# A change to a kernel

A Trainium2 kernel in raw Bass. Each change is traced through the code before it is run; then its result is given, and at the end why.

## The inputs

From the reference program:

~~~python
D_MODEL = 1024
BATCH = 1
SEQ = 1024
DEPTH = 2
DEC_BATCH = 8
DEC_SEQ = 1
PAST_LEN = 2048
PAGE_SIZE = 128
N_A = (DEPTH + 1) // 2
N_B = DEPTH - N_A
A_HEADS = 4
A_INNER = D_MODEL
A_HDIM = A_INNER // A_HEADS
CONV_W = 4
A_CHUNK = 128
B_GROUPS = ((128, 1), (512, 4), (2048, 16))
N_GROUPS = len(B_GROUPS)
B_HEADS = 4
B_HDIM = D_MODEL // 8
B_WIDTH = B_HEADS * B_HDIM
B_BLOCK = 128
N_MEM = 256
M_HEADS = 4
M_HDIM = D_MODEL // 8
M_WIDTH = M_HEADS * M_HDIM
ROPE_THETA = 10000.0
EPS = 1e-6
A_IN = 3 * A_INNER + 2 * M_WIDTH
B_IN = N_GROUPS * B_WIDTH + B_WIDTH + 2 * M_WIDTH
KV_B = N_GROUPS * 2 * B_WIDTH
kernel_name = 'yoco_mlstm_dilated_attn_step'
~~~

The reference program's inputs, by name, type and shape:

~~~text
x_prompt: float32 [1, 1024, 1024]
x_sample: float32 [8, 1, 1024]
mem_prompt: float32 [1, 256, 1024]
state_conv: float32 [1, 8, 3, 1024]
state_C: float32 [1, 8, 4, 256, 256]
state_n: float32 [1, 8, 4, 256]
state_m: float32 [1, 8, 4]
cache_win0: float32 [8, 128, 2, 4, 128]
cache_win1: float32 [8, 512, 2, 4, 128]
cache_win2: float32 [8, 2048, 2, 4, 128]
cache_mem_kv: float32 [2, 8, 256, 2, 4, 128]
g_pre: float32 [2, 1024]
g_post: float32 [2, 1024]
w_in_a: float32 [1, 1024, 4096]
conv_w_a: float32 [1, 4, 1024]
conv_b_a: float32 [1, 1024]
w_q_a: float32 [1, 4, 256, 256]
w_k_a: float32 [1, 4, 256, 256]
w_v_a: float32 [1, 4, 256, 256]
w_if_a: float32 [1, 3072, 8]
b_if_a: float32 [1, 8]
g_hn_a: float32 [1, 1024]
skip_a: float32 [1, 1024]
w_out_a: float32 [1, 1536, 1024]
g_kv: float32 [1024]
w_kv_b: float32 [1024, 3072]
w_in_b: float32 [1, 1024, 3072]
w_out_b: float32 [1, 1024, 1024]
w_mkv: float32 [2, 1024, 1024]
~~~

## The kernel

This version passes the check below. Parts that the changes do not touch are left out, as marked.

~~~python
import itertools
from contextlib import ExitStack
import concourse.bass as bass
from concourse import mybir
F32 = mybir.dt.float32
BF16 = mybir.dt.bfloat16
ALU = mybir.AluOpType
ACT = mybir.ActivationFunctionType
AX = mybir.AxisListType
P = 128
T = 1024
NS = 8
W = T + NS
SEG = W // 3
D = 1024
KT = D // P
H = 4
HP = H * NS
CH = 128
NCH = T // CH
NMEM = 256
EPS = 1e-6
SCALE = 128 ** -0.5
STRIDES = (1, 4, 16)
NEG = -1e30
ROW_STATE, ROW_CW, ROW_CB, ROW_GPRE, ROW_GPOST, ROW_GHN, ROW_SKIP, ROW_GKV, NROW = 0, 24, 28, 29, 31, 33, 34, 35, 36
C_ID, C_ONE, C_AVG_D, C_AVG_H, C_CAUSAL, C_SEL = 0, 128, 256, 384, 512, 640
# ... lines 28 to 31 left out
        self.sem, self.n = sem, 0
    def up(self, by=1):
        self.n += by
        return self.sem
def build(nc, a, o):
    with ExitStack() as ctx:
# ... lines 38 to 40 left out
        def sig(name):
            if name not in signals:
                signals[name] = Signal(ctx.enter_context(nc.semaphore(name)))
            return signals[name]
        HT = sb("HT", [P, KT * W])
        BIG = sb("BIG", [P, 24 * W])
        WT = 1040
        WK = sb("WK", [P, 8 * WT])
        SLOT = 1536
        NSLOT = 3
        RING = sb("RING", [P, NSLOT * SLOT])
        TRIG = sb("TRIG", [P, 2 * W])
        CST = sb("CST", [P, C_END])
        VEC = sb("VEC", [P, KT, NROW])
        XTRA = sb("XTRA", [P, NCH * 3 * CH])
# ... lines 56 to 60 left out
        PS = ctx.enter_context(nc.psum_tensor("PS", [P, 8, 512], F32))
# ... lines 62 to 69 left out
        merge_d = dram("window_outputs", [T, 3, 520])
        rr_d = dram("mlstm_rows", [NCH, H, 2, CH])
        ident = CST[:, C_ID:C_ID + P]
# ... lines 73 to 96 left out
        COEF = SM[:, 132:132 + 96].rearrange("p (i k) -> p i k", k=3)
# ... lines 98 to 100 left out
        SHARE = SM[:, 552:648].rearrange("p (c g h) -> p c g h", c=8, g=3)
# ... lines 102 to 106 left out
        def tile_of(w, n0, kts=KT):
# ... lines 108 to 155 left out
        PAIRS = []
# ... lines 157 to 160 left out
        for x, first in (("zg", 3), ("qm", 4), ("zm", 5)):
# ... lines 162 to 164 left out
        ITEM = {it["name"]: n for n, it in enumerate(items)}
# ... lines 166 to 217 left out
        def pe_proj(pe, name, rhs, kts=KT, before=None):
# ... lines 219 to 234 left out
        def xt0(kt, lo=0, hi=W):
# ... lines 236 to 357 left out
        step = sig("vector_steps")
# ... lines 359 to 567 left out
        BS = WK[:, 2080:5152].rearrange("p (b h x t) -> p b h x t", b=3, h=H, x=2)
        VA = WK[:, 5152:5672].rearrange("p (b n) -> p b n", b=2)
        KW = WK[:, 5672:6184].rearrange("p (b n) -> p b n", b=2)
        DD = WK[:, 6184:6440].rearrange("p (b n) -> p b n", b=2)
# ... lines 572 to 575 left out
        DEN = SM[:, 392:396].rearrange("p (b x) -> p b x", b=2)
# ... lines 577 to 864 left out
        def pair_act(act, i):
            act.wait_ge(sig("prod_done").sem, i + 1)
            nc.scalar.activation(CTP[:, i % 3, :], CTP[:, i % 3, :], ACT.Copy,
                                 scale=COEF[:, i, 2:3]).then_inc(sig("c_decayed").up(), 1)
# ... lines 869 to 897 left out
                    .then_inc(sig("out_weights_loaded").sem, 16)
# ... lines 899 to 967 left out
        def stage3_dve(dve):
# ... lines 969 to 997 left out
            for h in range(H):
# ... lines 999 to 1017 left out
                nc.vector.tensor_tensor(
                    hq(h).rearrange("p (v w) -> p v w", v=2)[:, :, T:W], t0, t1, ALU.add).then_inc(step.up(), 1)
                dve.wait_ge(step.sem, step.n)
                dve.wait_ge(*read_of(f"o{h}_1"))
                gate = TRIG[:, 0:2 * W] if h == 0 else BIG[:, (h * 6 + 2) * W:(h * 6 + 4) * W]
                nc.vector.tensor_tensor(hq(h), hq(h), gate, ALU.mult).then_inc(step.up(), 1)
                dve.wait_ge(step.sem, step.n)
                nc.vector.tensor_tensor(big(h * 6 + 2), big(h * 6), big(h * 6 + 1),
                                        ALU.add).then_inc(sig("values_summed").up(), 1)
            center(3)
# ... lines 1028 to 1034 stand in the diff
            at = 0
            for what, size in (("scores", nt * HP), ("cols", 4), ("row", nt * P + nt), ("turned", 2 * nt * HP),
                               ("diag", nt * HP), ("qk", nt * HP)):
                m[what] = misc[:, at:at + size]
                at += size
            SMP[name] = dict(nt=nt, base=base, values=None, key=key, value=value, query=query, tiles=tiles, queries=queries,
                             prods=prods, m=m, free=free, new=new, bank=bank, scale=scale, by_tile=by_tile)
# ... lines 1042 to 1050 left out
        def whole_group(name, n):
            return name == "D" and n >= 2 * NS
        def key_buffer(name, n):
            return (len(SMP[name]["tiles"]) + (n - 2 * NS) // 4) if whole_group(name, n) else n % len(SMP[name]["tiles"])
        def key_tile(name, n):
            return LATE_KEYS[:, n - 2 * NS, :] if whole_group(name, n) else SMP[name]["tiles"][key_buffer(name, n)]
# ... lines 1057 to 1063 left out
            return tile_loaded[value_buffer(name, b)].sem, LOADS[name, "value", b]
        def count_loads():
# ... lines 1066 to 1078 left out
            for name in "ADB":
                c = SMP[name]
                for k in range(c["nt"] * NS):
                    buf = query_buffer(name, k)
                    if loads_query(name, k):
                        n[buf] += 16
# ... lines 1085 to 1091 stand in the diff
        def loads_query(name, n):
# ... lines 1093 to 1099 stand in the diff
        def sample_load(sp, name, n):
            c = SMP[name]
            b, t = unit_of(c, n)
            if n == 2 * NS and name == "D":
                sp.wait_ge(sig("rotated").sem, 24)
                for half in range(2):
                    at = slice(4 * half, 4 * half + 4)
                    sp.dma_start(LATE_KEYS[:, at, :], wins[2][at, :, 0, :].rearrange("b p n -> p b n"))\
                        .then_inc(key_loaded(name, n + 4 * half)[0], 16)
            elif not whole_group(name, n):
                nb = len(c["tiles"])
# ... lines 1111 to 1121 left out
                         c["query"](b, t).partition_broadcast(P)).then_inc(query_loaded[buf].sem, 16)
# ... lines 1123 to 1135 left out
                sp.dma_start(value_tiles(name, b)[t], c["value"](b, t)).then_inc(s, 16)
# ... lines 1137 to 1143 left out
                pool.wait_ge(query_loaded[buf].sem, LOADS[name, "query", n])
                if n >= npr:
                    pool.wait_ge(sig("key_sums").sem, u - npr + 1)
                nc.gpsimd.tensor_tensor(c["prods"][n % npr], key_tile(name, n),
                                        c["queries"][buf], ALU.mult).then_inc(sig("key_products").up(), 1)
        def samples_scores_dve(dve, name, units):
            c = SMP[name]
            sc = c["m"]["scores"].rearrange("p (t h b) -> p t h b", t=c["nt"], h=H)
            for n in units:
# ... lines 1153 to 1155 left out
                nc.vector.tensor_reduce(
                    sc[:, t, :, b:b + 1], c["prods"][n % len(c["prods"])].rearrange("p (h d) -> p h d", h=H), AX.X, ALU.add).then_inc(sig("key_sums").up(), 1)
# ... lines 1158 to 1165 left out
        def samples_dve(dve, name):
            c = SMP[name]
            m, nt = c["m"], c["nt"]
            nr = nt * P + (nt if c["new"] else 0)
            row, cols = m["row"][0:HP, 0:nr], m["cols"][0:HP, :]
            _, _, _, read, n_read = small_product(name, "ss")
            dve.wait_ge(read.sem, n_read)
# ... lines 1173 to 1178 stand in the diff
            ins = nc.vector.tensor_scalar(row, row, cols[:, 2:3], None, ALU.mult)
# ... lines 1180 to 1188 stand in the diff
            finish(PS[:, 7, 0:HP])
        def samples_act(act, name):
            c = SMP[name]
            m, nt = c["m"], c["nt"]
            nr = nt * P + (nt if c["new"] else 0)
            row, cols = m["row"][0:HP, 0:nr], m["cols"][0:HP, :]
            s, ready, n_ready, read, _ = small_product(name, "ss")
            act.wait_ge(ready.sem, n_ready)
            nc.scalar.activation(row, PS[0:HP, s, 0:nr], ACT.Copy).then_inc(read.up(), 1)
            act.wait_ge(sig("sample_max").sem, c["order"] + 1)
            nc.scalar.activation(row, row, ACT.Exp, bias=cols[:, 0:1], scale=c["scale"],
                                 accum_out=cols[:, 1:2]).then_inc(sig("sample_exp").up(), 1)
        def samples_turned_act(act, name):
# ... lines 1202 to 1206 left out
            nc.scalar.activation(m["turned"][:, 0:n], PS[:, s, 0:n], ACT.Copy).then_inc(read.up(), 1)
# ... lines 1208 to 1230 left out
                last = nc.tensor.transpose(PS[:, s, t * HP:(t + 1) * HP], m["row"][0:HP, t * P:(t + 1) * P],
                                           ident[0:HP, 0:HP])
            if c["new"]:
                last = nc.tensor.matmul(PS[:, s, nt * HP:2 * nt * HP], ones[0:HP, :], m["diag"][0:HP, :],
                                        start=True, stop=True)
# ... lines 1236 to 1255 left out
        def sample_values_act(act, name, b):
# ... lines 1257 to 1259 left out
            for t in range(1, c["nt"]):
                for h in range(H):
                    x = v[t][:, h * P:(h + 1) * P]
                    at = t * HP + h * NS + b
# ... lines 1264 to 1298 left out
        def memory_samples(name, l, base, order, tiles, queries, prods, q_row, free, bank=None, misc=TRIG[:, 0:1024]):
            kv = a["cache_mem_kv"][l].rearrange("b (t p) x h d -> b t p x (h d)", p=P)
            samples(name, 2, base, key=lambda b, t: kv[b, t, :, 0, :], value=lambda b, t: kv[b, t, :, 1, :],
                    query=lambda b, t: qs_d[q_row].rearrange("(h b) d -> b h d", b=NS)[b],
                    tiles=tiles, queries=queries, prods=prods, misc=misc, free=free, bank=bank)
# ... lines 1304 to 1327 left out
        def memory_keys_pe(pe, g):
            pe.wait_ge(sig("memory_loaded").sem, 16 if g == MEM_A else 32)
            for h in range(H):
                for t in range(2):
                    at = (h % 2) * NMEM + t * P
# ... lines 1333 to 1452 left out
        def step_dve(dve, g, s):
# ... lines 1454 to 1469 left out
            if s >= 2:
                w, i, pair = u - 2, (s - 2) // 2, s % 2
                ps = PS[:, 6 + w % 2, 0:2 * P]
                dve.wait_ge(*count("out_ready", w + 1))
                if g in MEM:
                    m = MEM[g]
                    dst = tiles4(m.q0, m.stride)[:, 2 * pair:2 * pair + 2, i * P:(i + 1) * P]
                    ins = nc.vector.tensor_copy(dst, ps.rearrange("p (h n) -> p h n", h=2))
                else:
# ... lines 1479 to 1482 left out
                    ins = nc.vector.tensor_copy(OUTR[:, i % 2, 2 * P * pair:2 * P * (pair + 1)], ps)
# ... lines 1484 to 1537 left out
        def stage4_act(act):
# ... lines 1539 to 1547 left out
            for x in range(SEG0 + 1):
                for s in steps_a(x):
                    step_act(act, MEM_A, s)
                if x < SEG0:
                    act.wait_ge(sig("projections_done").sem, x + 1)
                    at = x % 3 * SEG
# ... lines 1554 to 1560 left out
            for kt in range(KT, 12):
                act.dma_start(OUT["A"].piece(kt), a["w_out_a"][0][kt * P:(kt + 1) * P, :])\
                    .then_inc(sig("late_weights_loaded").sem, 16)
            act.dma_start(OUT["A"].post, a["g_post"][0].partition_broadcast(P)).then_inc(sig("late_weights_loaded").sem, 16)
            samples_act(act, "A")
            samples_turned_act(act, "A")
        def stage4_dve(dve):
# ... lines 1568 to 1573 left out
                        samples_scores_dve(dve, "A", [u])
            memory_gate_dve(dve, MEM_A)
# ... lines 1576 to 1581 stand in the diff
            for n in range(1, KT):
                dve.wait_ge(sig("squared").sem, KT * NORMS.index(x) + n + 1)
                if n > 1:
                    dve.wait_ge(*squares_added(x, n - 1))
                nc.vector.tensor_tensor(wk(7), wk(7), square_tile(n), ALU.add).then_inc(sig("squares_added").up(), 1)
        BLOCKS = (0, 1, 2, 6, 7, 8, 3, 4, 5)
        BANKS = (0, 2, 4, 0, 2, 6, 4, 0, 6)
        NB = len(BLOCKS)
# ... lines 1590 to 1594 left out
        def rows_of(u):
            return P if u < 8 else NS
        def token_rows(prompt, sample, u):
            return prompt[u * P:(u + 1) * P, :] if u < 8 else sample
        x1_rows = (x1_d[0:T, :], x1_d[T:W, :])
        OUT = {
# ... lines 1601 to 1611 left out
        def nth(x, i):
            return NB * "AB".index(x) + i + 1
        def small(x, i, k):
            return SM[0:rows_of(BLOCKS[i]), 464 + 8 * i + k:465 + 8 * i + k]
        def squares_of(x, i, k):
            return (3 * i if x == "A" else 3 * NB + 2 * i) + k + 1
        def roots_of(x, i, k):
            return (2 * i if x == "A" else 2 * NB + i) + k + 1
# ... lines 1620 to 1627 stand in the diff
            if i >= 2:
                sp.wait_ge(*rows_saved(x, i - 2))
                if x == "A":
                    sp.wait_ge(sig("block_normed").sem, i - 1)
# ... lines 1632 to 1641 stand in the diff
                                            c.piece(kt)[:, half * 512:(half + 1) * 512],
                                            start=(kt == 0), stop=(kt == c.kts - 1))
# ... lines 1644 to 1655 stand in the diff
        def block_turn(pe, x, i):
            if x == "B":
                return
            n = rows_of(BLOCKS[i])
            pe.wait_ge(sig("block_normed").sem, i + 1)
            for kt in range(KT):
                last = nc.tensor.transpose(PS[:, BANKS[i] + kt // 4, (kt % 4) * P:(kt % 4) * P + n],
# ... lines 1663 to 1673 left out
        def columns_turn(pe, x, n, blocks):
            pe.wait_ge(sig("columns_copied").sem, columns_at(x, n))
            for i in blocks:
                lo = (BLOCKS[i] - 6) * P
                rows = rows_of(BLOCKS[i])
# ... lines 1679 to 1684 left out
        def out_pe(pe, x, free0, free1, weights0, weights1):
            c, order = OUT[x], SMP[x]["order"]
            slots = VALUE_SLOTS[x]
            def value(i):
# ... lines 1689 to 1745 left out
        def block_root_act(act, x, i, k, src, bias):
            act.wait_ge(sig("block_squares").sem, squares_of(x, i, 1 + k))
            nc.scalar.activation(small(x, i, 4 + k), src, ACT.Sqrt, bias=bias, scale=1.0 / D)\
                .then_inc(sig("block_root").up(), 1)
        def block_act(act, x, i):
            c, n = OUT[x], rows_of(BLOCKS[i])
# ... lines 1752 to 1761 stand in the diff
        def block_norm_act(act, x, i):
            c, n = OUT[x], rows_of(BLOCKS[i])
            if x == "A":
                act.wait_ge(sig("block_sum").sem, nth(x, i))
                nc.scalar.activation(c.t(i)[0:n], c.x(i)[0:n], ACT.Square, accum_out=small(x, i, 3))\
                    .then_inc(sig("block_squares").up(), 1)
# ... lines 1768 to 1776 left out
        def h_copy_act(act, x, i):
            if x == "A":
                act.wait_ge(sig("block_turned").sem, i + 1)
                nc.scalar.activation(h_rows(i, 0), turned_rows(i, 0), ACT.Copy).then_inc(sig("h_copied_by_act").up(), 1)
# ... lines 1781 to 1784 left out
        def out_act(act, x):
            act.wait_ge(sig("ym_ready").sem, 4 * "AB".index(x) + 4)
# ... lines 1787 to 1802 left out
            h_copy_act(act, x, 5)
            for i in (6, 7):
# ... lines 1805 to 1811 stand in the diff
                .then_inc(sig("block_bias").up(), 1)
            dve.wait_ge(sig("block_root").sem, roots_of(x, i, 0))
            nc.vector.reciprocal(small(x, i, 6), small(x, i, 4)).then_inc(step.up(), 1)
            dve.wait_ge(step.sem, step.n)
            if i == 0:
                dve.wait_ge(*post_loaded(x))
            for half in range(2):
                at = slice(half * 512, (half + 1) * 512)
# ... lines 1820 to 1822 left out
            last.then_inc(sig("block_read").up(), 1)
            dve.wait_ge(sig("block_read").sem, nth(x, i))
            dve.wait_ge(*x_loaded(x, i))
            nc.vector.tensor_tensor(c.x(i)[0:n], c.x(i)[0:n], c.t(i)[0:n], ALU.add).then_inc(sig("block_sum").up(), 1)
        def block_norm_dve(dve, x, i):
            c, n = OUT[x], rows_of(BLOCKS[i])
            if x == "A":
                dve.wait_ge(sig("block_root").sem, roots_of(x, i, 1))
                nc.vector.reciprocal(small(x, i, 7), small(x, i, 5)).then_inc(step.up(), 1)
# ... lines 1832 to 1837 left out
        def out_dve(dve, x, sample_out):
            first, second = (8, 8) if x == "A" else (2, 5)
# ... lines 1840 to 1866 left out
                    h_sum(dve, 0, t)
            block_all_dve(dve, x, 7)
# ... lines 1869 to 1875 stand in the diff
                if i + 2 < NB:
                    load_x(sp, x, i + 2)
# ... lines 1878 to 1884 left out
        def stage5_pe(pe):
            def free0(pe):
                pe.wait_ge(sig("projections_copied").sem, SEG0)
            def free1(pe):
                pe.wait_ge(*count("out_read", unit(MEM_A, 16)))
            out_pe(pe, "A", free0, free1, (sig("out_weights_loaded").sem, 128), (sig("late_weights_loaded").sem, 80))
        def stage5_act(act):
            out_act(act, "A")
        def stage5_pool(pool):
# ... lines 1894 to 1897 left out
            sum_pair(pool, 0)
            scale_pair(pool, 1)
# ... lines 1900 to 1902 left out
        OUTR = WK[:, 7168:8208].rearrange("p (b n) -> p b n", b=2)
# ... lines 1904 to 1910 stand in the diff
        CLASSES = (1, 4, 8)
# ... lines 1912 to 1925 left out
        ORDER = ((A11, B11), (S2, T2), (A12, B21), (S3, T3), (S1, T1), (A22, T4), (S4, B22))
        NPROD = len(ORDER)
        NUNIT = 2 * len(PAIRS)
        SLOTS = NPROD * NUNIT
# ... lines 1930 to 1936 left out
        def pair_raw(p):
            return RING[:, 2048 * (p % 2):2048 * (p % 2 + 1)].rearrange("p (k x n) -> p k x n", k=KT, x=2)
# ... lines 1939 to 1971 left out
        def pair_loaded(p):
            return slot_loaded[p % 2].sem, n_loaded[p % 2] + 16 * (p // 2 + 1)
        def load_pair(sp, p):
            if p >= 2:
                sp.wait_ge(*product_done(2 * p - 3, NPROD - 1))
# ... lines 1977 to 1979 left out
            sp.dma_start(pair_raw(p).rearrange("p k x n -> p k (x n)"),
                         w[:, n0:n0 + 2 * P].rearrange("(k p) n -> p k n", p=P)).then_inc(pair_loaded(p)[0], 16)
        def scale_pair(pool, p):
            pool.wait_ge(*pair_loaded(p))
            raw = pair_raw(p).rearrange("p k x n -> p k (x n)")
            row = PAIRS[p][3]
            for k in (0, 4):
                last = nc.gpsimd.tensor_tensor(raw[:, k:k + 4], raw[:, k:k + 4],
# ... lines 1988 to 1994 stand in the diff
            s4, s4_last = S4_AT[p % 2]
            def then(ins):
                ins.then_inc(sig("pool_steps").up(), 1)
                pool.wait_ge(sig("pool_steps").sem, sig("pool_steps").n)
            nc.gpsimd.tensor_tensor(s3, a11, a21, ALU.subtract)
            then(nc.gpsimd.tensor_tensor(a21, a21, a22, ALU.add))
            then(nc.gpsimd.tensor_tensor(s2, a21, a11, ALU.subtract))
            nc.gpsimd.tensor_tensor(quads(s4), a12[:, 0:3], s2[:, 0:3], ALU.subtract)
            nc.gpsimd.tensor_tensor(s4_last, a12[:, 3], s2[:, 3], ALU.subtract).then_inc(sig("weights_summed").up(), 1)
# ... lines 2004 to 2011 left out
        def product_done(u, j):
            return sig("projections_done").sem, SEG0 + NPROD * u + j + 1
# ... lines 2014 to 2040 left out
            return [n for n in range(3 * NS) if key_slot(n) == x]
# ... lines 2042 to 2051 stand in the diff
            return 2 * P if (a == 0 and i > 0) or (a == 1 and i % 2 == 1) else P
        def mask_of(a, i):
# ... lines 2054 to 2057 left out
        def stat_of(a, s):
            i, pair = s // 2, s % 2
# ... lines 2060 to 2078 left out
        def output_rows(g, i):
            w, rows = block_of(g, i, merge_d.rearrange("(j r) g n -> g r j n", r=CLASSES[g])[g])
            return w[rows]
        def turned_v(g, h, i):
            x, rows = block_of(g, i, [natural(big(v_tile(h), 0, T), CLASSES[g])[:, :, r] for r in range(CLASSES[g])])
            return x[:, rows]
        wins = [a[f"cache_win{g}"].rearrange("b (r d) x h e -> b r d x (h e)", d=STRIDES[g])[:, :, 0]
                for g in range(3)]
        FREE_B = [WK[:, 3072:3584], WK[:, 3584:4096], BIG[:, 23 * W + 24:23 * W + 536], XTRA[:, 2560:3072]]
        LATE_KEYS = BIG[:, RAW * W:RAW * W + 4096].rearrange("p (b n) -> p b n", b=NS)
        LATE_B = [BIG[:, 8 * W + 6144 + 512 * n:8 * W + 6144 + 512 * (n + 1)] for n in range(4)]
# ... lines 2090 to 2096 stand in the diff
                        values=[[WK[:, at:at + 512] for at in (4096, 4608, 5120)],
                                [WK[:, at:at + 512] for at in (5632, 3072, 3584)]])
        memory_samples("B", 1, 40, 2, FREE_B[0:2] + LATE_B[0:2], [FREE_B[2], LATE_B[2]], [FREE_B[3], LATE_B[3]], 1, None, bank=6, misc=MISC_B)
        SMP["B"].update(small=dict(ss=5, sp=6),
                        values=[[WK[:, at:at + 512], WK[:, at + 512:at + 1024]] for at in (4096, 5120, 0, 1024)])
        count_loads()
        def store_rows(sp, g, i):
# ... lines 2104 to 2107 left out
            for x, src in ((0, KN[kn % 2]), (1, VN[:, i, :])):
                sp.dma_start(window_rows(g, i, x), src).then_inc(sig(f"window_rows{kn % 2}_stored").sem, 16)
        def store_outputs(act, g, i):
# ... lines 2111 to 2119 stand in the diff
            sp.dma_start(MASKF[:, 0:M_PAIR], a["c_masks"][:, 0:M_PAIR]).then_inc(sig("layer_b_constants").sem, 16)
            for n in range(2):
# ... lines 2122 to 2124 left out
            for x in range(SLOTS):
# ... lines 2126 to 2136 left out
                if x == SHARES:
                    for i in (6, 7):
                        sp.wait_ge(*out_stored(2, i))
# ... lines 2140 to 2152 stand in the diff
                if x >= B_KEYS:
                    if x == B_KEYS:
# ... lines 2155 to 2162 left out
            sp.wait_ge(sig("key_sums").sem, SMP["B"]["base"] + 2 * NS)
# ... lines 2164 to 2166 left out
            sp.wait_ge(*product_done(NUNIT - 1, NPROD - 1))
            for b in range(4):
                value_load(sp, "B", b)
            sp.wait_ge(sig("ym_ready").sem, 8)
            for i in range(2):
                load_x(sp, "B", i)
            for b in range(4, NS):
                value_load(sp, "B", b)
# ... lines 2175 to 2181 stand in the diff
            kind, pair, gi = kind_of(u), u // 2 % 2, u % 2
            g, d = int(kind[1]), CLASSES[int(kind[1])]
            pool.wait_ge(sig("turned_by_angle").sem, rotated_before(u + 1))
            if kind[0] == "k" and pair == 0 and gi == 0 and g > 0:
# ... lines 2186 to 2196 left out
        def layer_b_pool(pool):
# ... lines 2198 to 2204 left out
            for x in range(SLOTS):
                u, j = x // NPROD - 1, x % NPROD
# ... lines 2207 to 2209 left out
                    nc.gpsimd.tensor_copy(KVS[:, g, 1, :].rearrange("p (h b) -> p h b", h=H),
                                          cols4(v_tile(0), 1, T, W)).then_inc(sig("values_moved").up(), 1)
# ... lines 2212 to 2223 stand in the diff
            if i == 0:
                complete(pe, first_unit(f"v{g}") + 3)
# ... lines 2226 to 2243 left out
        def merged_turn_pe(pe, c):
            pe.wait_ge(sig("merged").sem, c + 1)
            if c >= 2:
                pe.wait_ge(sig("yd_blocks").sem, c - 1)
            elif c == 0:
# ... lines 2249 to 2255 stand in the diff
                block_turn(pe, "A", 8)
            for g, i in turns_at(x):
# ... lines 2258 to 2322 left out
        def layer_b_pe(pe):
# ... lines 2324 to 2328 left out
            for x in range(SLOTS, SLOTS + 4):
                for _ in woven_pe(pe, x):
                    pass
            def free0(pe):
                complete(pe, NUNIT - 1)
# ... lines 2334 to 2341 stand in the diff
                act.wait_ge(*count("out_ready", unit(g - 1, 16)))
            ins = nc.scalar.activation(VN[:, i, :], PS[:, 3 + i % 2, :], ACT.Copy)
            if i in OWN[g]:
# ... lines 2345 to 2347 left out
                ins = nc.scalar.activation(KN[kn % 2], PS[:, 5 + i % 2, :], ACT.Copy)
            ins.then_inc(sig("rows_copied").up(), 1)
        def query_rows_d_act(act, g):
# ... lines 2351 to 2357 left out
            nc.scalar.activation(ROWS_V, PS[0:HP, 7, 2 * P:3 * P], ACT.Copy).then_inc(sig("query_rows_read").up(), 1)
# ... lines 2359 to 2364 left out
        def product_copy_act(act, x):
# ... lines 2366 to 2370 left out
            kind = kind_of(u)
            act.wait_ge(*product_done(u, j))
            if j == 0:
                first = u - first_unit(kind)
# ... lines 2375 to 2377 left out
                elif kind[0] == "v":
                    g = int(kind[1])
                    if g == 0 and first == 2:
                        act.wait_ge(*rows_saved("A", 8))
# ... lines 2382 to 2387 stand in the diff
                        act.wait_ge(sig("values_moved").sem, 3)
                    elif kind == "qm":
                        act.wait_ge(sig("rotated").sem, 24)
                    else:
                        act.wait_ge(*count("scores_ready", unit(2, 16)))
# ... lines 2393 to 2406 stand in the diff
            for x in range(SLOTS + 4):
                product_copy_act(act, x - 1)
                if x == 2:
# ... lines 2410 to 2415 stand in the diff
                    query_rows_d_act(act, g)
                if x == TURN_MKV:
# ... lines 2418 to 2457 left out
            act.dma_start(OUT["B"].post, a["g_post"][1].partition_broadcast(P)).then_inc(sig("late_weights_loaded").sem, 16)
# ... lines 2459 to 2464 left out
        def product_sum_dve(dve, x):
# ... lines 2466 to 2473 left out
            if j == 1:
                dve.wait_ge(*copied(u, 0))
                ins = nc.vector.tensor_tensor(u2, u3, b_bank, ALU.add)
            elif j == 3:
                ins = nc.vector.tensor_tensor(u3, u3, b_bank, ALU.add)
            elif j == 4:
                dve.wait_ge(*summed(u, U3))
                ins = nc.vector.tensor_tensor(big(n2, mid, hi), u3, c_bank, ALU.add)
            elif j == 5:
                dve.wait_ge(*summed(u, U3))
                ins = nc.vector.tensor_tensor(u3, u3, a_bank, ALU.subtract)
            else:
                dve.wait_ge(*summed(u, U2))
                ins = nc.vector.tensor_tensor(u2, u2, c_bank, ALU.add)
# ... lines 2488 to 2504 left out
        def shares_dve(dve):
# ... lines 2506 to 2518 left out
            for g in range(3):
                ins = nc.vector.tensor_tensor(total[:, :, g, :], total[:, :, g, :], SHARE[:, :, g, :], ALU.mult)
# ... lines 2521 to 2523 left out
            do(nc.vector.reciprocal(top, top))
            for g in range(3):
                ins = nc.vector.tensor_tensor(SHARE[:, :, g, :], SHARE[:, :, g, :], top, ALU.mult)
            ins.then_inc(sig("shares_steps").up(), 1)
            dve.wait_ge(sig("shares_steps").sem, 2)
        def merge_dve(dve, c):
# ... lines 2530 to 2536 stand in the diff
                    last.then_inc(step.up(), 1)
                    dve.wait_ge(step.sem, step.n)
            last.then_inc(sig("merged").up(), 1)
        def gate_dve(dve, c):
            dve.wait_ge(sig("merged_turned").sem, c + 1)
# ... lines 2542 to 2546 left out
        def layer_b_dve(dve):
            def do(ins):
                ins.then_inc(step.up(), 1)
                dve.wait_ge(step.sem, step.n)
            def windows_out(ps):
# ... lines 2552 to 2555 left out
                for g in range(3):
                    p_new = m["turned"][:, (3 + g) * HP:(4 + g) * HP]
                    do(nc.vector.tensor_tensor(t, p_new, KVS[:, g, 1, :], ALU.mult))
                    ins = nc.vector.tensor_tensor(y, y, t, ALU.add)
# ... lines 2560 to 2568 left out
            for x in range(SLOTS + 4):
# ... lines 2570 to 2589 left out
                samples_scores_dve(dve, "D", keys_at(x))
                if x == SCORES_D - 1:
# ... lines 2592 to 2597 stand in the diff
                    merge_dve(dve, c)
                for b in values_at(x - 1):
                    sample_values_dve(dve, "D", b)
                if x == QUERY_B - 1:
                    sample_out_dve(dve, "D", windows_out)
                if B_KEYS + 4 <= x < SLOTS and x % 2 == 1:
                    for n in itertools.islice(b_keys, 2):
                        samples_scores_dve(dve, "B", [n])
            memory_gate_dve(dve, MEM_B)
# ... lines 2607 to 2612 stand in the diff
            def _(sp):
                stage0_sp(sp)
# ... lines 2615 to 2624 left out
                for i in (7, 8):
                    sp.wait_ge(*rows_saved("B", i))
# ... lines 2627 to 2675 left out
def constants():
# ... lines 2677 to 2686 left out
    pair = np.where((j <= i) & (i // 64 == j // 64), 0.0, NEG)
# ... lines 2688 to 2690 left out
    half = P // 2
# ... lines 2692 to 2703 left out
    for name, value in [(n, _np.ascontiguousarray(inputs[n])) for n in _INS] + list(constants().items()):
# ... lines 2705 to 2711 left out
~~~

## The check

Each version is built for the chip and then run in the instruction-level simulator with its race detector on. The run must end, and the outputs must be finite and agree with the reference within bounds. A version can fail by a data race, a semaphore race, a deadlock, NaN or inf, wrong values, a read of memory that it has not written, or a refusal by the build. The simulator fills memory that was never written with NaN and refuses most reads of bytes that still belong to an earlier tile.

## Change 1, to the kernel above

~~~diff
--- before.py
+++ after.py
@@ -1028,7 +1028,7 @@
             finish(3)
         SMP = {}
         tile_loaded = [sig(f"tile{n}_loaded") for n in range(4)]
-        query_loaded = [sig(f"query{n}_loaded") for n in range(3)]
+        query_loaded = [sig(f"query{n}_loaded") for n in range(2)]
         def samples(name, nt, base, key, value, query, tiles, queries, prods, misc, free, new=None, bank=None,
                     scale=SCALE, by_tile=False):
             m = {}
@@ -1085,7 +1085,7 @@
                     LOADS[name, "query", k] = n[buf]
         def query_buffer(name, n):
             if name == "D":
-                return (n - 2 * NS) % 3 if whole_group(name, n) else 0
+                return n % 2 if whole_group(name, n) else 0
             return (n // per_query(name)) % len(SMP[name]["queries"])
         def per_query(name):
             return SMP[name]["nt"] if name == "B" else 1
@@ -1093,7 +1093,7 @@
             return n % per_query(name) == 0
         def query_held(name, n):
             if name == "D":
-                return max(2 * NS, n - 2) if whole_group(name, n) else n
+                return max(2 * NS, n - 1) if whole_group(name, n) else n
             return n - (len(SMP[name]["queries"]) - 1) * per_query(name)
         def products_before(name, n):
             return sig("key_products").sem, SMP[name]["base"] + n
@@ -1173,6 +1173,11 @@
             nc.vector.tensor_reduce(cols[:, 0:1], row, AX.X, ALU.max, negate=True).then_inc(step.up(), 1)
             dve.wait_ge(step.sem, step.n)
             nc.vector.tensor_scalar(cols[:, 0:1], cols[:, 0:1], c["scale"], None, ALU.mult).then_inc(sig("sample_max").up(), 1)
+        def samples_probs_dve(dve, name):
+            c = SMP[name]
+            m, nt = c["m"], c["nt"]
+            nr = nt * P + (nt if c["new"] else 0)
+            row, cols = m["row"][0:HP, 0:nr], m["cols"][0:HP, :]
             dve.wait_ge(sig("sample_exp").sem, c["order"] + 1)
             nc.vector.reciprocal(cols[:, 2:3], cols[:, 1:2]).then_inc(step.up(), 1)
             dve.wait_ge(step.sem, step.n)
@@ -1180,9 +1185,9 @@
             if c["new"]:
                 ins.then_inc(step.up(), 1)
                 dve.wait_ge(step.sem, step.n)
-                for t in range(nt):
-                    ins = nc.vector.tensor_scalar(m["diag"][0:HP, t * HP:(t + 1) * HP], ident[0:HP, 0:HP],
-                                                  row[:, nt * P + t:nt * P + t + 1], None, ALU.mult)
+                ins = nc.vector.tensor_tensor(m["diag"][0:HP, :].rearrange("p (t n) -> p t n", t=nt),
+                                              ident[0:HP, 0:HP].unsqueeze(1).to_broadcast([HP, nt, HP]),
+                                              row[:, nt * P:nr].unsqueeze(2).to_broadcast([HP, nt, HP]), ALU.mult)
             ins.then_inc(sig("sample_probs").up(), 1)
         def sample_out_dve(dve, name, finish):
             dve.wait_ge(sig("sample_out_done").sem, SMP[name]["order"] + 1)
@@ -1576,6 +1581,7 @@
             for u in keys:
                 samples_scores_dve(dve, "A", [u])
             samples_dve(dve, "A")
+            samples_probs_dve(dve, "A")
         def square_tile(n):
             return wk(7) if n == 0 else wk(5 + n % 2)
         def add_squares(dve, x):
@@ -1620,8 +1626,10 @@
         def x_loaded(x, i):
             n = sum(1 for y in "AB" for j in range(NB) if j % 2 == i % 2 and nth(y, j) <= nth(x, i))
             return sig(f"x_rows{i % 2}_loaded").sem, 16 * n
+        def halves_of(x, i):
+            return 2 if x == "B" and i == NB - 1 else 1
         def rows_saved(x, i):
-            n = sum(1 for y in "AB" for j in range(NB) if j % 2 == i % 2 and nth(y, j) <= nth(x, i))
+            n = sum(halves_of(y, j) for y in "AB" for j in range(NB) if j % 2 == i % 2 and nth(y, j) <= nth(x, i))
             return sig(f"rows{i % 2}_out").sem, 176 + 16 * n
         def load_x(sp, x, i):
             c, u = OUT[x], BLOCKS[i]
@@ -1632,10 +1640,16 @@
             sp.dma_start(c.x(i)[0:rows_of(u)], token_rows(*c.x_in, u)).then_inc(x_loaded(x, i)[0], 16)
         def save_rows(sp, x, i):
             c, u = OUT[x], BLOCKS[i]
-            sp.wait_ge(sig("block_sum").sem, nth(x, i))
-            sp.dma_start(token_rows(*c.x_out, u), c.x(i)[0:rows_of(u)]).then_inc(rows_saved(x, i)[0], 16)
+            rows = token_rows(*c.x_out, u)
+            for n in range(halves_of(x, i)):
+                at = slice(n * D // halves_of(x, i), (n + 1) * D // halves_of(x, i))
+                sp.wait_ge(sig("block_sum").sem, nth(x, i) + n)
+                sp.dma_start(rows[:, at], c.x(i)[0:rows_of(u), at]).then_inc(rows_saved(x, i)[0], 16)
         def block_products(pe, x, i, kts, after=lambda kt: None):
             c, u = OUT[x], BLOCKS[i]
+            if halves_of(x, i) == 2:
+                half_products(pe, x, i, kts)
+                return
             for kt in kts:
                 for half in range(2):
                     last = nc.tensor.matmul(PS[:, BANKS[i] + half, :], c.src(kt, u * P, (u + 1) * P),
@@ -1644,12 +1658,21 @@
                 if kt == c.kts - 1:
                     last.then_inc(sig("block_products").up(), 1)
                 after(kt)
+        def half_products(pe, x, i, kts):
+            c, u = OUT[x], BLOCKS[i]
+            for half in range(2):
+                for kt in kts:
+                    last = nc.tensor.matmul(PS[:, BANKS[i] + half, :], c.src(kt, u * P, (u + 1) * P),
+                                            c.piece(kt)[:, half * 512:(half + 1) * 512],
+                                            start=(kt == 0), stop=(kt == c.kts - 1))
+                last.then_inc(sig("block_products").up(), 1)
         def bank_free(pe, x, i):
             j = {3: 0, 4: 1, 6: 2, 7: 3, 8: 5}[i]
             if x == "A":
                 h_copied(pe, j + 1)
             else:
                 pe.wait_ge(sig("block_read").sem, nth(x, j))
+                pe.wait_ge(sig("block_squares").sem, squares_of(x, j, 1))
         def h_copied(pe, n):
             pe.wait_ge(sig("h_copied_by_act").sem, n)
             pe.wait_ge(sig("h_copied_by_dve").sem, n)
@@ -1752,10 +1775,13 @@
             act.wait_ge(sig("block_products").sem, nth(x, i))
             if i >= 2 and x == "A":
                 act.wait_ge(sig("block_turned").sem, i - 1)
-            elif i >= 2:
-                act.wait_ge(sig("block_sum").sem, nth(x, i - 2))
+            junk = c.t(i) if x == "A" else (BIG[:, 23 * W:23 * W + D], WK[:, 2112:2112 + D])[i % 2]
+            if i >= 2 and x == "B":
+                act.wait_ge(sig("block_squares").sem, squares_of(x, i - 2, 1))
             for half in range(2):
-                nc.scalar.activation(c.t(i)[0:n, half * 512:(half + 1) * 512], PS[0:n, BANKS[i] + half, :], ACT.Square,
+                if half == 1 and x == "B" and i == NB - 1:
+                    act.wait_ge(sig("block_products").sem, nth(x, i) + 1)
+                nc.scalar.activation(junk[0:n, half * 512:(half + 1) * 512], PS[0:n, BANKS[i] + half, :], ACT.Square,
                                      accum_out=small(x, i, half)).then_inc(sig("block_squares").up(), 1)
             act.wait_ge(sig("block_bias").sem, nth(x, i))
             block_root_act(act, x, i, 0, small(x, i, 1), small(x, i, 2))
@@ -1805,7 +1831,33 @@
                 block_all_act(act, x, i)
                 h_copy_act(act, x, i)
             block_act(act, x, 8)
+        def last_block_dve(dve, x, i):
+            c, n = OUT[x], rows_of(BLOCKS[i])
+            halves = [slice(half * 512, (half + 1) * 512) for half in range(2)]
+            if i == 0:
+                dve.wait_ge(*post_loaded(x))
+            if i >= 2:
+                dve.wait_ge(sig("block_sum").sem, nth(x, i - 2))
+            for half in range(2):
+                dve.wait_ge(sig("block_squares").sem, squares_of(x, i, half))
+                last = nc.vector.tensor_tensor(c.t(i)[0:n, halves[half]], PS[0:n, BANKS[i] + half, :], c.post[0:n, halves[half]],
+                                               ALU.mult)
+                if half == 0:
+                    nc.vector.tensor_scalar(small(x, i, 2), small(x, i, 0), 1.0 / D, EPS, ALU.mult, ALU.add)\
+                        .then_inc(sig("block_bias").up(), 1)
+            last.then_inc(sig("block_read").up(), 1)
+            dve.wait_ge(sig("block_root").sem, roots_of(x, i, 0))
+            nc.vector.reciprocal(small(x, i, 6), small(x, i, 4)).then_inc(step.up(), 1)
+            dve.wait_ge(step.sem, step.n)
+            dve.wait_ge(sig("block_read").sem, nth(x, i))
+            dve.wait_ge(*x_loaded(x, i))
+            for at in halves if i == NB - 1 else [slice(0, D)]:
+                nc.vector.scalar_tensor_tensor(out=c.x(i)[0:n, at], in0=c.t(i)[0:n, at], scalar=small(x, i, 6),
+                                               in1=c.x(i)[0:n, at], op0=ALU.mult, op1=ALU.add).then_inc(sig("block_sum").up(), 1)
         def block_dve(dve, x, i):
+            if x == "B":
+                last_block_dve(dve, x, i)
+                return
             c, n = OUT[x], rows_of(BLOCKS[i])
             dve.wait_ge(sig("block_squares").sem, squares_of(x, i, 0))
             nc.vector.tensor_scalar(small(x, i, 2), small(x, i, 0), 1.0 / D, EPS, ALU.mult, ALU.add)\
@@ -1869,7 +1921,7 @@
             h_copy_dve(dve, x, 7)
             block_dve(dve, x, 8)
         def post_loaded(x):
-            return (sig("late_weights_loaded").sem, 80) if x == "A" else (sig("late_weights_loaded").sem, 96)
+            return (sig("late_weights_loaded").sem, 80) if x == "A" else (sig("late_weights_loaded").sem, 128)
         def out_sp(sp, x):
             for i in range(NB):
                 save_rows(sp, x, i)
@@ -1904,7 +1956,7 @@
         ROWSTAT = WK[:, 8208:8240].rearrange("p (b n) -> p b n", b=4)
         KN = [PROB[:, x, :] for x in range(2)]
         VN = BIG[:, 8 * W:8 * W + 4096].rearrange("p (i n) -> p i n", i=8)
-        MERGE = [BIG[:, 8 * W + 1560 * x:8 * W + 1560 * (x + 1)].rearrange("p (g n) -> p g n", g=3) for x in range(2)]
+        MERGE = [BIG[:, at:at + 1560].rearrange("p (g n) -> p g n", g=3) for at in (8 * W, 8 * W + 1560, 6 * W)]
         SQB = XTRA[:, 1536:1632].rearrange("p (g n) -> p g n", g=3)
         ROWS_QK, ROWS_V = XTRA[0:HP, 640:896], SM[0:HP, 0:P]
         OWN = [7], [1, 3, 5, 7], list(range(8))
@@ -1988,7 +2040,21 @@
                                                VEC[:, k:k + 4, row:row + 1].to_broadcast([P, 4, 2 * P]), ALU.mult)
             last.then_inc(sig("pool_steps").up(), 1)
             pool.wait_ge(sig("pool_steps").sem, sig("pool_steps").n)
+        def scale_quarter_act(act, p, q):
+            if q == 0:
+                act.wait_ge(*pair_loaded(p))
+            row = PAIRS[p][3]
+            for k in (2 * q, 2 * q + 1):
+                x = pair_raw(p)[:, k].rearrange("p x n -> p (x n)")
+                last = nc.scalar.activation(x, x, ACT.Copy, scale=VEC[:, k, row:row + 1])
+            if q == 3:
+                last.then_inc(sig("scaled_by_act").up(), 1)
+        def scaled_pair_at(x):
+            p = x // (2 * NPROD) + 1
+            return [p] if 2 <= p < len(PAIRS) and x % (2 * NPROD) == 7 else []
         def sum_pair(pool, p):
+            if p >= 2:
+                pool.wait_ge(*scaled_by_act("pair", p))
             raw = pair_raw(p)
             a11, a12, a21, a22 = raw[:, 0:4, 0], raw[:, 4:8, 0], raw[:, 0:4, 1], raw[:, 4:8, 1]
             s2, s3 = quads(S2_AT[p % 2]), quads(S3_AT[p % 2])
@@ -2042,10 +2108,10 @@
         def queries_at(x):
             return [g for g in range(3) if 84 * (g + 1) + 5 == x]
         def values_at(x):
-            return [b for b in range(NS) if 286 + 3 * b == x]
+            return [b for b in range(NS) if 287 + 3 * b == x]
         def merged_at(x):
             return [c for c in range(8) if 292 + 5 * c // 2 == x]
-        SHARES, SCORES_D, PROBS_D, TURN_MKV, QUERY_B, B_KEYS = 284, 283, 285, 314, 315, 316
+        SHARES, SCORES_D, PROBS_D, TURN_MKV, QUERY_B, B_KEYS = 284, 283, 286, 314, 315, 316
         def nk_of(a, i):
             if a in MEM:
                 return NMEM
@@ -2090,7 +2156,7 @@
         MISC_B = XTRA[:, 1632:2560]
         samples("D", 3, 16, key=lambda b, t: wins[t][b, :, 0, :], value=lambda b, t: wins[t][b, :, 1, :],
                 query=lambda b, t: qs_d[2 + t].rearrange("(h b) d -> b h d", b=NS)[b],
-                tiles=FREE_B[0:2], queries=[FREE_B[2], FREE_B[0], FREE_B[1]], prods=FREE_B[3:4], misc=MISC_B, free=None,
+                tiles=FREE_B[0:2], queries=[FREE_B[2], FREE_B[0]], prods=FREE_B[3:4], misc=MISC_B, free=None,
                 new=(lambda t: SQB[:, t, :].rearrange("p (h b) -> p h b", h=H), lambda t: KVS[:, t, 0, :],
                      lambda t: KVS[:, t, 1, :]), bank=3, scale=1.0, by_tile=True)
         SMP["D"].update(order=1, small=dict(ss=3, sp=4),
@@ -2111,9 +2177,9 @@
             act.wait_ge(*count("out_read", unit(g, 2 * i + 2)))
             act.dma_start(output_rows(g, i), OUTR[:, i % 2, :]).then_inc(sig(f"outputs{i % 2}_saved").sem, 16)
         def load_merge(sp, c):
-            if c >= 2:
-                sp.wait_ge(sig("merged_turned").sem, c - 1)
-            sp.dma_start(MERGE[c % 2], merge_d[c * P:(c + 1) * P]).then_inc(sig(f"merge{c % 2}_loaded").sem, 16)
+            if c >= 3:
+                sp.wait_ge(sig("merged_turned").sem, c - 2)
+            sp.dma_start(MERGE[c % 3], merge_d[c * P:(c + 1) * P]).then_inc(sig(f"merge{c % 3}_loaded").sem, 16)
         def layer_b_sp(sp):
             sp.wait_ge(sig("layer_b_constants").sem, 16)
             sp.wait_ge(sig("block_products").sem, NB)
@@ -2140,13 +2206,13 @@
                     for g in range(3):
                         sp.dma_start(STATS[:, :, g, :], merge_d.rearrange("(c p) g n -> p c g n", p=P)[:, :, g, 512:520],
                                      allow_slow_non_contiguous=True).then_inc(sig("layer_b_constants").sem, 16)
-                    for c in range(2):
+                    for c in range(3):
                         load_merge(sp, c)
                     sp.wait_ge(sig("rotated").sem, 24)
                     load_memory_kv(sp, 1, MEM_B)
                 for c in merged_at(x - 4):
-                    if c + 2 < 8:
-                        load_merge(sp, c + 2)
+                    if c + 3 < 8:
+                        load_merge(sp, c + 3)
                 for b in values_at(x - 3):
                     if b + 2 < NS:
                         value_load(sp, "D", b + 2)
@@ -2175,7 +2241,7 @@
             out_sp(sp, "B")
         def load_piece(engine, n):
             engine.dma_start(OUT["B"].piece(n), a["w_out_b"][0][n * P:(n + 1) * P, :])\
-                .then_inc(sig("out_weights_loaded").sem, 16)
+                .then_inc(sig("out_weights_loaded" if n < 6 else "late_weights_loaded").sem, 16)
         def rotated_before(u):
             return sum(1 for n in range(u) if turns_by_angle(n))
         def move(pool, u):
@@ -2212,12 +2278,8 @@
                 samples_pool(pool, "D", keys_at(x + 2))
                 if j == 3 and u >= 0 and turns_by_angle(u):
                     move(pool, u)
-                p = x // (2 * NPROD) + 1
-                if 2 <= p < len(PAIRS):
-                    if x % (2 * NPROD) == 5:
-                        scale_pair(pool, p)
-                    if x % (2 * NPROD) == 8:
-                        sum_pair(pool, p)
+                for p in scaled_pair_at(x - 1):
+                    sum_pair(pool, p)
             samples_pool(pool, "B", range(2 * NS))
         def turn_pe(pe, g, i):
             n = 8 * g + i
@@ -2249,7 +2311,7 @@
                 pe.wait_ge(*count("out_read", unit(2, 16)))
             for h in range(H):
                 last = nc.tensor.transpose(PS[:, 5 + c % 2, h * P:(h + 1) * P],
-                                           MERGE[c % 2][:, 0, h * P:(h + 1) * P], ident)
+                                           MERGE[c % 3][:, 0, h * P:(h + 1) * P], ident)
             last.then_inc(sig("merged_turned").up(), 1)
         def woven_pe(pe, x):
             if x == 4:
@@ -2334,8 +2396,7 @@
                 pe.wait_ge(sig("yd_ready").sem, 1)
             def free1(pe):
                 pe.wait_ge(*count("out_read", unit(MEM_B, 16)))
-            weights = sig("out_weights_loaded").sem, 256
-            out_pe(pe, "B", free0, free1, weights, weights)
+            out_pe(pe, "B", free0, free1, (sig("out_weights_loaded").sem, 224), (sig("late_weights_loaded").sem, 128))
         def turn_act(act, g, i):
             act.wait_ge(sig("rows_turned").sem, 8 * g + i + 1)
             if i == 0 and g > 0:
@@ -2382,6 +2443,8 @@
                     if g > 0 and first == 0:
                         act.wait_ge(sig("rows_turned").sem, 8 * g)
                         act.wait_ge(sig("values_moved").sem, g)
+                elif kind == "zm" and first == 2:
+                    act.wait_ge(sig("merged_turned").sem, 8)
                 elif first == 0:
                     if kind == "zg":
                         act.wait_ge(sig("rows_turned").sem, 24)
@@ -2393,14 +2456,15 @@
             nc.scalar.activation(big(n2 if j == 0 else n1, lo, mid), PS[:, banks(u)[0], 0:mid - lo],
                                  ACT.Copy).then_inc(sig("projections_copied").up(), 1)
         def scaled_by_act(kind, n):
-            order = [(what, k) for x in range(SLOTS) for what, at in (("merge", merged_at), ("value", values_at)) for k in at(x)]
+            order = [(what, k) for x in range(SLOTS)
+                     for what, at in (("pair", scaled_pair_at), ("merge", merged_at), ("value", values_at)) for k in at(x)]
             return sig("scaled_by_act").sem, order.index((kind, n)) + 1
         def merged_act(act, c):
-            act.wait_ge(sig(f"merge{c % 2}_loaded").sem, 16 * (c // 2 + 1))
+            act.wait_ge(sig(f"merge{c % 3}_loaded").sem, 16 * (c // 3 + 1))
             if c == 0:
                 act.wait_ge(sig("shares_steps").sem, 2)
             for h in range(H):
-                y = MERGE[c % 2][:, 0, h * P:(h + 1) * P]
+                y = MERGE[c % 3][:, 0, h * P:(h + 1) * P]
                 last = nc.scalar.activation(y, y, ACT.Copy, scale=SHARE[:, c, 0, h:h + 1])
             last.then_inc(sig("scaled_by_act").up(), 1)
         def layer_b_act(act):
@@ -2410,6 +2474,9 @@
                     block_norm_act(act, "A", 8)
                 if x == 4:
                     h_copy_act(act, "A", 8)
+                for q in range(4):
+                    for p in scaled_pair_at(x + 3 - q):
+                        scale_quarter_act(act, p, q)
                 for g, i in turns_at(x):
                     turn_act(act, g, i)
                 for g in queries_at(x):
@@ -2530,7 +2597,7 @@
             dve.wait_ge(*scaled_by_act("merge", c))
             for g in (1, 2):
                 for h in range(H):
-                    y, x = (MERGE[c % 2][:, n, h * P:(h + 1) * P] for n in (0, g))
+                    y, x = (MERGE[c % 3][:, n, h * P:(h + 1) * P] for n in (0, g))
                     last = nc.vector.scalar_tensor_tensor(out=y, in0=x, scalar=SHARE[:, c, g, h:h + 1], in1=y,
                                                           op0=ALU.mult, op1=ALU.add)
                 if g == 1:
@@ -2592,6 +2659,8 @@
                     samples_new_dve(dve, "D")
                 if x == SCORES_D:
                     samples_dve(dve, "D")
+                if x == SCORES_D + 1:
+                    samples_probs_dve(dve, "D")
                 if x == SHARES + 6:
                     shares_dve(dve)
                 for c in merged_at(x - 1):
@@ -2607,6 +2676,7 @@
             for n in b_keys:
                 samples_scores_dve(dve, "B", [n])
             samples_dve(dve, "B")
+            samples_probs_dve(dve, "B")
             out_dve(dve, "B", sample_memory_out(16, 4, 1, 1, "B"))
         with nc.Block() as block:
             @block.sync
~~~

### Trace

1. Hunks in order:
 - query semaphores and D query buffers go from three to two, with `query_held`;
 - `samples_dve` is split, and `diag` becomes one broadcast `tensor_tensor`;
 - block 8 of B saves in two halves (`rows0_out`, `block_sum`);
 - `half_products` (banks 6, 7) and the `bank_free` wait;
 - ACT square junk moves to BIG tile 23 or WK 2112:3136;
 - `last_block_dve`;
 - `late_weights_loaded` 96 becomes 128, and `out_weights_loaded` 256 becomes 224;
 - MERGE gets a third buffer at `6 * W`;
 - pair scaling moves from Pool to ACT (`scaled_by_act`);
 - `values_at` and `PROBS_D` move one slot later;
 - a `zm` wait is added on `merged_turned`.

2. Query buffers. For n=16 the buffer is 0 (FREE_B[2]) and held = max(16,15) = 16, so products 0..15 are done. For n=17 the buffer is 1 (FREE_B[0], key tile of n=14) and held is 16, so key 14 has been consumed. For n=18 the buffer is 0 and held is 17, which covers product 16. For n=23 the buffer is 1 and held is 22, which covers product 21. Each load follows the last product on its buffer, so two loads never share a semaphore in flight. B lists two queries. A's list is in left-out lines.

3. Split probabilities. A and B call both functions in sequence. D runs `samples_dve` at 283 and `samples_probs_dve` at 284; `PROBS_D` is 286 and the first value slot is 287. Could the later wait close a cycle? ACT's exp needs only `sample_max`, which is issued earlier. The diag operands all have shape [32,3,32]: ident repeated over t, and row columns 384..386 repeated over n. Row is ordered by `step`. All start at partition 0 in SBUF, and the product equals the old loop's.

4. Halved block. `nth("B", 8)` is 18. `block_products` gets increment 18 after bank 6 and 19 after bank 7. ACT waits 18, then 19 before half 1. `block_sum` gets 18 and 19, and `save_rows` waits 18 then 19. `rows_saved("B", 8)` counts both halves, so the final wait is for the full sum. `load_x(8)` waits for block 6, before either half is issued. `half_products` would miscount if it were called with partial kts; that call is in left-out lines. A last block has no visible reason for a split.

5. PSUM between ACT and DVE. `last_block_dve` waits `squares_of(x, i, half)` before reading that half's bank, so the two engines do not meet in one bank. Bank reuse: block 3 waits for 0, 4 for 1, 6 for 2, 7 for 3, 8 for 5, each with `block_read` and the second square. PE writing bank 7 while ACT reads bank 6 touches different banks.

6. Arithmetic and ordering in `last_block_dve`. t = PS * post, then x = t * small6 + x, which is the scaled value plus the residual. The root is sqrt(sq1/D + (sq0/D + EPS)), and bias is signalled after half 0, before ACT needs it. The reciprocal is waited through `step`. t is waited through `block_read`, and t(i-2) through `block_sum`. x is waited through `x_loaded`. The Trainium skill's page on VectorE warns that DRAIN does not cover a same-engine read-after-write; every such read here has a semaphore wait. One PSUM input per instruction is legal.

7. Junk buffers. Does WK 2112:3136 meet B's key tile at 3072? B's score product needs all the key sums, and `samples_act` for B must precede the output probabilities, so those reads are finished. B's values occupy WK 0:2048 and 4096:6144, both disjoint. BIG 23W:23W+1024 contains query buffer FREE_B[2], which is finished by the same chain. Repeated use waits on the second square of i-2. The locations of B's x, t and src are in left-out lines.

8. Weights. Early: 128 from A plus six pieces (96) = 224. Late: 80 from A plus B post 16 plus two pieces 32 = 128. Both waits are full sums. `weights0` then covers pieces 0..5 and `weights1` covers 6 and 7. The kt split inside `out_pe` is in left-out lines. `post_loaded("B")` = 128 is also the full total.

9. Third MERGE. Loads 0, 1, 2 are issued at 284. Load c+3 waits `merged_turned` c+1, which frees buffer c%3. c=3 is expected at 16*(3//3+1) = 32 on `merge0_loaded`, and c=7 at 48 on `merge1_loaded`. ACT, DVE and PE all index by c%3. The new bytes span 6W..6W+1560, tiles 6 and 7. The loads come behind `out_stored(2, ...)`. The later writer appears to be the second `zm` pair: `first == 2` makes ACT wait `merged_turned` 8. The last merge is slot 309, well before unit 46 at slot 322, so no cycle follows. DVE's writes to those tiles follow PE products issued after the transposes, and the Trainium skill says MATMULs complete in program order. Whether LATE_KEYS or a `qm` tile touches tile 6 depends on left-out constants.

10. ACT scaling. p=2 has its slot at 21: quarters at ACT iterations 18, 19, 20, 21, and Pool sums at 22, as before. Pair 2's load needs unit 1's last product, slot 13, so iteration 18 can proceed. p=21 is at 287, p=22 at 301 and p=23 at 315, with Pool at 316 and unit 46 at 322. k runs 0..7 over the four quarters, and the scale is a [P,1] SBUF operand.

11. Is the `scaled_by_act` order the issue order? The pair step stands at the top of the ACT iteration, and the list puts pair before merge and value in the same slot. At 287 a pair and value 0 coincide, pair first. At 299 and 302 merge precedes value, as the list already had it. Pool's missing `pair_loaded` wait is carried by ACT's wait at q=0. The old products on the S buffers are covered the same way, since the load itself waited for them.

12. Weighing. No count or buffer lifetime in printed lines fails. The riskiest new access is the MERGE load at `6 * W` against projection writes into tiles 6 and 7, closed by `act.wait_ge(sig("merged_turned").sem, 8)`; the junk areas come next. The remaining doubt lies in left-out address constants. The forecast is a pass.

Verdict before the run: it passes the check (chance of passing: 75 in 100).

### Result

The version passed the check. It also gave the right result on a Trainium2 chip.

## Why change 1 passed

A near version failed with a data race:

~~~text
PsumBankConflict: PSUM bank conflict (core 0): Activation READ(PS) and the earlier DVE READ(PS) both use PSUM bank 0, partitions 0-31, and nothing orders them: the earlier instruction is DVE instruction #1406 and engine Activation is only synchronized with DVE instructions through #1402.
Prior Instruction I-6760 : DVE TensorTensor wait:S[block_products]>=10 out=[dt.float32@BIG_set+21672:[[24768, 128], [1, 512]]] in=[dt.float32@PS_set:[[4096, 128], [1, 512]], dt.float32@WK_set+7168:[[8320, 128], [1, 512]]] op=AluOpType.mult 
[cut]
~~~

From that version to this one:

~~~diff
--- before.py
+++ after.py
@@ -1840,11 +1840,11 @@
                 dve.wait_ge(sig("block_sum").sem, nth(x, i - 2))
             for half in range(2):
-                dve.wait_ge(sig("block_products").sem, nth(x, i) + (half if i == NB - 1 else 0))
+                dve.wait_ge(sig("block_squares").sem, squares_of(x, i, half))
                 last = nc.vector.tensor_tensor(c.t(i)[0:n, halves[half]], PS[0:n, BANKS[i] + half, :], c.post[0:n, halves[half]],
                                                ALU.mult)
+                if half == 0:
+                    nc.vector.tensor_scalar(small(x, i, 2), small(x, i, 0), 1.0 / D, EPS, ALU.mult, ALU.add)\
+                        .then_inc(sig("block_bias").up(), 1)
             last.then_inc(sig("block_read").up(), 1)
-            dve.wait_ge(sig("block_squares").sem, squares_of(x, i, 0))
-            nc.vector.tensor_scalar(small(x, i, 2), small(x, i, 0), 1.0 / D, EPS, ALU.mult, ALU.add)\
-                .then_inc(sig("block_bias").up(), 1)
             dve.wait_ge(sig("block_root").sem, roots_of(x, i, 0))
             nc.vector.reciprocal(small(x, i, 6), small(x, i, 4)).then_inc(step.up(), 1)
~~~

In `last_block_dve` the multiply by `c.post` reads PSUM before the root exists. The printed new code has no `block_root` wait ahead of that read, so something else must order it against ACT's Square of the same bank. That is `dve.wait_ge(sig("block_squares").sem, squares_of(x, i, half))`. For B block 0 it waits for 28 on bank 0, then 29 on bank 1. ACT has then finished with each bank, and DVE may read bank 0 while ACT squares bank 1.

The near version waited on `block_products` instead. Its message names a DVE TensorTensor with `wait:S[block_products]>=10`, which is `nth("B", 0)`, against an Activation read of bank 0. ACT's Square waits for the same 10, so one PE increment released both readers. The ACT instruction is not printed, but it is likely that Square.

The rule is in the message and on the Trainium skill's PSUM page: two engines may not use one bank and quadrant at once, even when both only read.

The new wait closes no cycle. Both squares need only PE products and earlier squares, and `block_bias`, which ACT's root needs, is issued after half 0. For reuse, `bank_free` waits for both `block_read` and the second square.

The trace in hindsight. The forecast was right. Step 5 decided it: it quotes the `squares_of(x, i, half)` wait and says ACT and DVE do not meet in one bank, which is the fault the near version shows. Step 6 adds that the bias is signalled after half 0, so no cycle forms. Steps 2, 4, 7, 8 and 9 left points to lines not printed: A's query list, partial kts, B's row addresses, the kt split in `out_pe`, and whether LATE_KEYS or a `qm` tile touches tile 6. The passing run showed no fault from any of them. The message also places t of block 0 at BIG 21672, which is 21 * 1032, so its 1024 columns end below the junk at 23 * W. Step 12 ranked the third MERGE buffer as riskiest; no run shows a fault there.

To carry over. When a VectorE read of PSUM is moved ahead of a wait that used to follow ScalarE's read of the same bank, check that it waits for ScalarE's completion in that bank and not only for the matmuls, since two reads in one bank and quadrant also collide.
